# A change to a kernel

A Trainium2 kernel in Tile. Each change is traced through the code before it is run; then its result is given, and at the end why.

## The inputs

From the reference program:

~~~python
D_MODEL = 1024
BATCH = 1
SEQ = 256
DEPTH = 2
MLA_HEADS = 8
MLA_NOPE = 64
MLA_ROPE = 32
MLA_V = 64
Q_LORA = 384
KV_LORA = 256
ROPE_BASE = 10000.0
DSA_HEADS = 8
DSA_DIM = 64
IDX_HEADS = 8
IDX_DIM = 32
TOPK_MAX = 256
D_MIX = MLA_HEADS * MLA_V + DSA_HEADS * DSA_DIM
N_EXPERTS = 16
N_GROUPS = 4
EXPERTS_PER_GROUP = N_EXPERTS // N_GROUPS
TOP_K_EXPERTS = 2
GROUP_SCORE_K = 2
D_FF_EXPERT = 512
ALPHA = (2.0 * DEPTH) ** 0.25
BETA = (8.0 * DEPTH) ** -0.25
Q_BLOCK = 128
LN_EPS = 1e-5
RMS_EPS = 1e-6
SPLIT_SIZES = (Q_LORA, KV_LORA, MLA_ROPE, DSA_HEADS * DSA_DIM, DSA_DIM, DSA_DIM,
               IDX_HEADS * IDX_DIM, IDX_DIM, IDX_HEADS)
SPLIT_POINTS = tuple(int(v) for v in np.cumsum(SPLIT_SIZES)[:-1])
IN_COLS = int(sum(SPLIT_SIZES))
DSA_V_START = int(sum(SPLIT_SIZES[:5]))
N_A_LAYERS = DEPTH // 2
N_B_LAYERS = DEPTH - N_A_LAYERS
HG_HEADS = 8
HG_DIM = D_MODEL // HG_HEADS
HG_CHUNK = 32
SW_Q_HEADS = 16
SW_KV_HEADS = 4
SW_WINDOW = 128
REL_BUCKETS = 32
def setup_inputs(seed=0):
    out = dict(first_inputs(seed))
    for name, value in second_inputs(seed + 1).items():
        if name != "x":
            out[name + "_2"] = value
    return out
def setup_inputs(seed=0):
    import zlib
    import numpy as np
    out = dict(_drawn_inputs(seed))
    spreads = {}
    factors = {'q_norm_g': 8.0,
     'kv_norm_g': 8.0,
     'router_bias': 3.987,
     'hgrn_lb_logits_2': 4.801,
     'hgrn_gnorm_w_2': 30.892,
     'swa_sinks_2': 24.175,
     'rel_bias_2': 4.093,
     'ffn_conv_b_2': 8.0}
    for name, (base, spread) in spreads.items():
        noise = np.random.default_rng([zlib.crc32(name.encode()), seed]).standard_normal(out[name].shape)
        drawn = base * np.exp(spread * noise) if base else spread * noise
        out[name] = __import__('jax').numpy.asarray(drawn.astype(out[name].dtype))
    for name, factor in factors.items():
        out[name] = (out[name] * factor).astype(out[name].dtype)
    return out
~~~

## The kernel

This version passes the check below. Parts that the changes do not touch are left out, as marked.

~~~python
# ... lines 1 to 4 stand in the diff
from concourse import mybir
from concourse._compat import with_exitstack
F32 = mybir.dt.float32
F32R = mybir.dt.float32r
BF = mybir.dt.bfloat16
U32 = mybir.dt.uint32
I32 = mybir.dt.int32
AF = mybir.ActivationFunctionType
ALU = mybir.AluOpType
AX = mybir.AxisListType
D = 1024
T = 256
KD = D // 128
ALPHA = 4.0 ** 0.25
LN_EPS = 1e-5
RMS_EPS = 1e-6
# ... lines 21 to 28 stand in the diff
    c[:, C_ID:C_ID + 128] = np.eye(128)
    c[:, C_MGT:C_MGT + 128] = r[None, :] > r[:, None]
    c[:, C_IOTA:C_IOTA + 64] = np.arange(64)[None, :]
    half = 16
    inv = np.float32(10000.0) ** (-np.arange(half, dtype=np.float32) / np.float32(half))
    for b in range(2):
        ang = (np.arange(128, dtype=np.float32) + 128 * b)[:, None] * inv[None, :]
        o = C_ROPE + b * 48
# ... lines 37 to 45 stand in the diff
        al[1, h * 256:(h + 1) * 256] = -s * np.arange(256)
    al[0, 2048:] = np.arange(256)
    al[1, 2048:] = 1.0
    m = np.zeros((128, 8, 128), np.uint32)
    for i in range(7):
        cc = 1 << i
# ... lines 52 to 55 left out
    oh = np.zeros((33, 384), np.float32)
# ... lines 57 to 65 left out
    def k(s, k, t=slice(None)):
        return s.t[k // 4][:, k % 4, t]
class Whole:
    def __init__(s, tile):
        s.t = tile
    def k(s, k, t=slice(None)):
# ... lines 72 to 99 stand in the diff
        l = s.ws.tile([128, 1024], F32R, tag="wl", name="wl")
        f = lambda t: t[:, :k * n].rearrange("p (k n) -> p k n", k=k)
# ... lines 102 to 113 stand in the diff
        n = H.shape[1]
        for i, (w, x) in enumerate(((H, xh), (L, xh), (H, xl))):
            for k in range(n):
                s.mm(out, w[:, k], x.k(k), i == 0 and k == 0, i == 2 and k == n - 1)
    def mm_t(s, out, b, xh, xl, units):
        t = slice(b * 128, (b + 1) * 128)
        for j, (k0, H, L) in enumerate(units):
            for i, (x, w) in enumerate(((xh, H), (xh, L), (xl, H))):
                n = H.shape[1]
                for k in range(n):
                    s.mm(out, x.k(k0 + k, t), w[:, k], j == 0 and i == 0 and k == 0,
# ... lines 125 to 131 stand in the diff
    def consts(s):
        nc, A = s.nc, s.A
        s.xn = s.st.tile([128, 2, D], F32, name="xn")
        for b in range(2):
            nc.sync.dma_start(s.xn[:, b], A["x"][b * 128:(b + 1) * 128])
        c = s.cp.tile([128, C_N], F32, name="c")
        nc.scalar.dma_start(c, A["cst"])
        s.c = c
# ... lines 140 to 146 stand in the diff
        nc.vector.tensor_copy(s.mgtb, s.mgt)
# ... lines 148 to 174 stand in the diff
    def xT_part(s, src, b, q):
        p = s.pb("pt")
        for j in range(4):
            c = 4 * q + j
            s.tr(p[:, j * 128:(j + 1) * 128], src[:, c * 128:(c + 1) * 128])
        pv = p.rearrange("p (a t) -> p a t", a=4)
# ... lines 181 to 183 left out
        s.nc.vector.tensor_tensor(l, pv, h.bitcast(F32), op=ALU.subtract)
    def xT(s):
        s.xh, s.xl = s.new_xT()
        for b in range(2):
            for q in range(2):
                s.xT_part(s.xn[:, b], b, q)
    def load_gb(s, pool, g, b, tag="gb"):
        gb = pool.tile([128, 2, D], F32, tag=tag, name="gb")
        for i, v in ((0, g), (1, b)):
            s.nc.gpsimd.dma_start(gb[:, i], bass.AP(tensor=v.tensor, offset=v.offset, ap=[[0, 128], [1, D]]))
# ... lines 194 to 223 stand in the diff
        j = pool.tile([128, 384], F32, tag="rmsn", name="rmsj", bufs=2)
        nc.scalar.activation(j[:, :n], p, AF.Square, accum_out=m[:, 0:1])
        nc.scalar.activation(m[:, 1:2], m[:, 0:1], AF.Sqrt, scale=1.0 / n, bias=s.eps[:, 1:2])
        nc.vector.reciprocal(m[:, 2:3], m[:, 1:2])
# ... lines 228 to 239 left out
        nc.vector.tensor_tensor(dst, a, w, op=ALU.add)
    def attn_probs(s, score, scale, pool, bias=None, sink=None):
        nc = s.nc
        sm = pool.tile([128, 4, 8], F32, tag="sm", name="sm", bufs=3)
        mx, nm, su, rc = sm[:, 0], sm[:, 1], sm[:, 2], sm[:, 3]
        pp = {}
        for b in range(2):
            S = 128 * (b + 1)
# ... lines 248 to 280 left out
    def attn_out(s, pp, v, mh, ml, chunk0, pool, rev=False):
# ... lines 282 to 300 left out
    def mixer(s, li):
        nc, A = s.nc, s.A
        v = nc.vector
        xh, xl = s.xh, s.xl
        w = A["w_in"][li].rearrange("(k p) c -> p k c", p=128)
        qg = lambda k: s.col[:, 3 * li + k:3 * li + k + 1]
        kg = lambda k: s.col[:, 6 + 2 * li + k:7 + 2 * li + k]
# ... lines 308 to 318 stand in the diff
                s.split(H[:, :, 0:256], L[:, :, 0:256], rkv[:, k0:k0 + 2])
                s.split(H[:, :, 256:392], L[:, :, 256:392], rm[:, k0:k0 + 2, 64:200])
                units.append((k0, H, L))
# ... lines 322 to 327 stand in the diff
            ckl = mp.tile([128, 2, T], F32R, name="ckl")
            kT = mp.tile([96, 8, T], F32, tag="kT", name="kT")
# ... lines 330 to 356 left out
            pr = s.pb("pr")
            for b in range(2):
                s.tr(pr[0:32, b * 128:(b + 1) * 128], krn[:, b])
            v.tensor_copy(kT[64:96], pr[0:32, None, :T].to_broadcast([32, 8, T]))
# ... lines 361 to 369 stand in the diff
            for k in range(2):
                s.split(H[:, k], L[:, k], ru[:, 0, k], kg(k))
            for cb in range(4):
                p = s.pb()
                cs = slice(cb * 128, (cb + 1) * 128)
# ... lines 375 to 386 left out
            def index_scores(b):
                S = 128 * (b + 1)
                acc = mp.tile([128, S], F32, tag=f"acc{b}", name="acc")
                for r in range(4):
# ... lines 391 to 398 stand in the diff
                        h = r + 4 * a
                        if r == 0 and a == 0:
                            v.tensor_scalar(acc, rv[:, a], iw[:, b, h:h + 1], 0.0, op0=ALU.mult, op1=ALU.add)
                        else:
                            v.scalar_tensor_tensor(acc, rv[:, a], iw[:, b, h:h + 1], acc, op0=ALU.mult, op1=ALU.add)
# ... lines 404 to 406 left out
            def select_rounds(b, acc):
                S = 128 * (b + 1)
                dg = slice(b * 128, (b + 1) * 128)
                wk = mp.tile([128, S], F32, tag=f"wk{b}", name="wk")
                m8 = mp.tile([128, 8], F32, tag="m8", name="m8", bufs=4)
                src = acc
                for rd in range(N_KEEP // 8):
                    v.max(m8, src)
                    v.match_replace(wk, m8, src, BIG_NEG)
                    src = wk
# ... lines 417 to 452 left out
            def dsa_probs(g):
                def score(j, b, pv, S):
                    h, r = 4 * g + j, (j % 2) * 64
                    al = s.alb[r:r + 2]
                    return [lambda: s.mm(pv, s.negI, masks[b], True, False),
                            lambda: s.mm(pv, dqT[g][r:r + 64, j // 2, b * 128:(b + 1) * 128], dkT[r:r + 64, :S],
                                         False, False),
                            lambda: s.mm(pv, al[:, h * 256 + b * 128:h * 256 + (b + 1) * 128], al[:, 2048:2048 + S],
                                         False, True)]
# ... lines 462 to 467 stand in the diff
                for _ in range(n):
                    for g in sel:
                        next(g, None)
# ... lines 471 to 477 stand in the diff
                rd = s.raw3(8, 256, w[:, :, 672 + 256 * g:928 + 256 * g])
                for cb in range(2):
                    s.proj_w1(8, rd, xh, xl, cb, lambda _, p: nc.scalar.activation(dqT[g][:, cb], p, AF.Copy))
# ... lines 481 to 486 left out
            gb = s.load_gb(mp, A["ln1_g"][li], A["ln1_b"][li], "kT")
# ... lines 488 to 493 left out
    def down(s, mh, ml, w, nk, gb, col=None, out=None, hold=4, start=0, y=None):
        y = y or [[s.pa("y") for _ in range(2)] for _ in range(2)]
        wv = w.rearrange("(k p) c -> p k c", p=128)
# ... lines 497 to 523 left out
    def tr_hl(s, n, nch, h, l):
# ... lines 525 to 527 left out
        pv = p[:, :nch * 128].rearrange("p (a t) -> p a t", a=nch)
        s.nc.scalar.activation(h, pv, AF.Copy)
        s.nc.vector.tensor_tensor(l, pv, h.bitcast(F32), op=ALU.subtract)
    def proj_w(s, nk, r, xh, xl, ncb, evac):
        for cb in range(ncb):
            H, L = s.hl(nk, 128)
            s.split(H, L, r[:, :, cb * 128:(cb + 1) * 128])
# ... lines 535 to 541 stand in the diff
        f = lambda t: t.rearrange("p k (r n) -> p k r n", r=rep)
# ... lines 543 to 652 stand in the diff
        nc, A = s.nc, s.A
# ... lines 654 to 684 stand in the diff
                    if c % 2:
                        nc.scalar.activation(xt[:, c], p[:, :T], AF.Copy)
                    else:
                        v.tensor_copy(xt[:, c], p[:, :T])
                xTe[g] = xt
                p = s.pb("pgt")
                pg = s.pb("pgs")
# ... lines 692 to 698 stand in the diff
                for e in range(2):
                    r = slice(64 * e, 64 * e + 64)
                    v.tensor_copy(gs[r, 2 * g:2 * g + 2], pg[r, :4].rearrange("p (q e) -> p q e", e=2)[:, :, e])
            def gate_up(p):
                x = xTe[p // 2][:, :, (p % 2) * 128:(p % 2) * 128 + 128]
                ps = []
                for w, nm in ((A["w_gate"], "pgg"), (A["w_up"], "pgu")):
                    pt = s.pa(nm)
                    ps.append(pt)
                    wv = [w[li, 2 * p + e].rearrange("(k p) f -> p k f", p=128) for e in range(2)]
                    for k0 in (0, 4):
                        r = [s.raw3(4, 512, wv[e][:, k0:k0 + 4]) for e in range(2)]
                        for kk in range(4):
                            k = k0 + kk
                            for e in range(2):
# ... lines 714 to 720 stand in the diff
            def down(p, ac):
                pt = s.pb("pat")
                for c in range(4):
                    s.tr(pt[:, c * 128:(c + 1) * 128], ac[:, c * 128:(c + 1) * 128])
                aT = mp.tile([128, 4, 2, 64], F32, tag="aT", name="aT", bufs=2)
                v.tensor_copy(aT, pt.rearrange("p (c e s) -> p c e s", c=4, e=2))
                wv = [A["w_down"][li, 2 * p + e].rearrange("(k p) d -> p k d", p=128) for e in range(2)]
                po = [s.pb("pdn") for _ in range(2)]
                for k0 in (0, 2):
                    r = [s.raw3(2, D, wv[e][:, k0:k0 + 2]) for e in range(2)]
                    for kk in range(2):
                        k = k0 + kk
                        for dh in range(2):
# ... lines 734 to 770 stand in the diff
        w = A["hgrn_w_in_2"][0].rearrange("(k p) c -> p k c", p=128)
        xh, xl = s.xh, s.xl
        with ExitStack() as es:
            hp = es.enter_context(s.tc.tile_pool(name="hg", bufs=1))
            s.ws = es.enter_context(s.tc.tile_pool(name="ws", bufs=4))
            lv = hp.tile([128, 8, 128], U32, name="lv")
            nc.gpsimd.dma_start(lv, A["lvl"])
            gb = s.load_gb(hp, A["ln_mix_g_2"][0], A["ln_mix_b_2"][0])
# ... lines 779 to 794 left out
            def block(j, i, st):
# ... lines 796 to 801 left out
                Q, K, F = st["Q"], st["K"], st["F"]
# ... lines 803 to 819 left out
            def levels(j, st):
                Q, K, F = st["Q"], st["K"], st["F"]
# ... lines 822 to 886 left out
            for b in range(2):
                for q in range(2):
# ... lines 889 to 897 left out
                    sq = s.st.tile([128, D], F32, tag="res", name="sq", bufs=1)[:, :512]
# ... lines 899 to 903 left out
            for b in range(2):
# ... lines 905 to 907 left out
                for q in range(2):
                    g = G[:, b, 512 * q:512 * q + 512]
                    v.tensor_tensor(g, g, po[b, q], op=ALU.mult)
                    g4 = g.rearrange("p (h d) -> p h d", h=4)
# ... lines 912 to 915 left out
    def ffn(s, li, out=None):
        nc, A = s.nc, s.A
        v = nc.vector
        NB = 22
        w = A["ffn_w_in_2"][li].rearrange("(k p) c -> p k c", p=128)
        xh, xl = s.xh, s.xl
# ... lines 922 to 938 stand in the diff
            def conv(p, j, nm):
                c = fp.tile([128, T], F32, tag=nm, name=nm, bufs=3)
                nc.scalar.activation(c, p, AF.Identity, scale=cc[:, 2, j:j + 1], bias=cc[:, 3, j:j + 1])
                v.scalar_tensor_tensor(c[:, 1:], p[:, :T - 1], cc[:, 1, j:j + 1], c[:, 1:], op0=ALU.mult, op1=ALU.add)
                v.scalar_tensor_tensor(c[:, 2:], p[:, :T - 2], cc[:, 0, j:j + 1], c[:, 2:], op0=ALU.mult, op1=ALU.add)
                return c
            for j0 in range(0, NB, 2):
                ra = s.raw3(8, 256, w[:, :, j0 * 128:(j0 + 2) * 128])
                rb = s.raw3(8, 256, w[:, :, (NB + j0) * 128:(NB + j0 + 2) * 128])
# ... lines 948 to 961 left out
    def swa(s):
        nc, A = s.nc, s.A
        v = nc.vector
        xh, xl = s.xh, s.xl
# ... lines 966 to 986 stand in the diff
            wkv = A["shared_w_kv_2"].rearrange("(k p) c -> p k c", p=128)
            J = s.c[:, C_J:C_J + 128]
# ... lines 989 to 1041 left out
    for li in range(2):
# ... lines 1043 to 1048 left out
def kernel(**inputs):
# ... lines 1050 to 1055 left out
    A = {k: nc.dram_tensor("in_" + k, a.shape, mybir.dt.from_np(a.dtype), kind="ExternalInput").ap()
# ... lines 1057 to 1062 left out
~~~

## The check

Each version is built for the chip and then run in the instruction-level simulator with its race detector on. The run must end, and the outputs must be finite and agree with the reference within bounds. A version can fail by a data race, a semaphore race, a deadlock, NaN or inf, wrong values, a read of memory that it has not written, or a refusal by the build. The simulator fills memory that was never written with NaN and refuses most reads of bytes that still belong to an earlier tile. Tile gives a tile its slot at its first write; tiles of one tag take their slots in the order in which the code first writes them, while other ready work may be reordered; a deadlock over slots is found when the kernel is built.

## Change 1, to the kernel above

~~~diff
--- before.py
+++ after.py
@@ -1,4 +1,5 @@
 from contextlib import ExitStack
+import ml_dtypes
 import numpy as np
 import concourse.bass as bass
 import concourse.tile as tile
@@ -21,8 +22,8 @@
 NEG = -1e30
 BIG_NEG = -3e38
 N_KEEP = 64
-C_ID, C_MGT, C_IOTA, C_ROPE, C_EDESC, C_J = 0, 128, 256, 320, 416, 432
-C_N = 560
+C_ID, C_MGT, C_IOTA, C_ROPE, C_J = 0, 128, 256, 320, 416
+C_N = 544
 def host_constants():
     c = np.zeros((128, C_N), np.float32)
     r = np.arange(128)
@@ -37,9 +38,8 @@
         c[:, o:o + 16] = np.cos(ang)
         c[:, o + 16:o + 32] = -np.sin(ang)
         c[:, o + 32:o + 48] = np.sin(ang)
-    c[:, C_EDESC:C_EDESC + 16] = 16 - np.arange(16)[None, :]
     c[:, C_J:C_J + 128] = np.eye(128)[::-1]
-    al = np.zeros((2, 8 * 256 + 256), np.float32)
+    al = np.zeros((2, 8 * 256 + 256), ml_dtypes.bfloat16)
     for h in range(8):
         s = 8.0 * 2.0 ** -(h + 1)
         al[0, h * 256:(h + 1) * 256] = s
@@ -72,28 +72,32 @@
         return s.t[:, k, t]
 class Net:
     RING = 8
+    RING2 = 5
     def __init__(s, ctx, tc, A, dump=None):
         s.ctx, s.tc, s.nc, s.A, s.dump = ctx, tc, tc.nc, A, dump or {}
         e = ctx.enter_context
         s.cp = e(tc.tile_pool(name="cp", bufs=1))
         s.ring = e(tc.tile_pool(name="ring", bufs=s.RING))
+        s.ring2, s.turn = None, -1
+        s.after = []
         s.st = e(tc.tile_pool(name="st", bufs=1))
+        s.dr = e(tc.tile_pool(name="dr", bufs=1, space=bass.MemoryType.DRAM))
         s.ps = e(tc.tile_pool(name="ps", bufs=4, space=bass.MemoryType.PSUM))
         s.consts()
     def pa(s, name="pa"):
         return s.ps.tile([128, 512], F32, tag="pa", name=name)
     def pb(s, name="pb"):
         return s.ps.tile([128, 512], F32, tag="pb", name=name)
-    def raw(s, cols, *parts):
-        t = s.ring.tile([128, 2048], F32, tag="raw", name="raw")
-        v = t[:, :cols]
-        for view, src in parts:
-            s.nc.sync.dma_start(view(v), src)
-        return v
+    def raw(s):
+        pool = s.ring
+        if s.ring2 is not None:
+            s.turn += 1
+            if s.turn % (s.RING + s.RING2) >= s.RING:
+                pool = s.ring2
+        return pool.tile([128, 2048], F32, tag="raw", name="raw")
     def raw3(s, k, n, src):
-        t = s.ring.tile([128, 2048], F32, tag="raw", name="raw")
-        v = t[:, :k * n].rearrange("p (k n) -> p k n", k=k)
-        s.nc.sync.dma_start(v, src)
+        v = s.raw()[:, :k * n].rearrange("p (k n) -> p k n", k=k)
+        s.tc.keep_in_program_order(s.nc.sync.dma_start(v, src))
         return v
     def hl(s, k, n):
         h = s.ws.tile([128, 1024], F32R, tag="wh", name="wh")
@@ -102,12 +106,15 @@
         return f(h), f(l)
     def split(s, h, l, src, g=None):
         nc = s.nc
-        if g is None:
-            nc.scalar.activation(h, src, AF.Copy)
-            nc.vector.tensor_tensor(l, src, h.bitcast(F32), op=ALU.subtract)
-        else:
-            nc.scalar.activation(h, src, AF.Copy, scale=g)
-            nc.vector.scalar_tensor_tensor(l, src, g, h.bitcast(F32), op0=ALU.mult, op1=ALU.subtract)
+        with ExitStack() as es:
+            for ins in s.after[:1] and s.after.pop(0):
+                es.enter_context(s.tc.issue_after(ins))
+            if g is None:
+                nc.scalar.activation(h, src, AF.Copy)
+                nc.vector.tensor_tensor(l, src, h.bitcast(F32), op=ALU.subtract)
+            else:
+                nc.scalar.activation(h, src, AF.Copy, scale=g)
+                nc.vector.scalar_tensor_tensor(l, src, g, h.bitcast(F32), op0=ALU.mult, op1=ALU.subtract)
     def mm(s, out, lhsT, rhs, start, stop):
         s.nc.tensor.matmul(out, lhsT, rhs, start=start, stop=stop, skip_group_check=True)
     def mm_w(s, out, H, L, xh, xl):
@@ -125,7 +132,7 @@
                          j == len(units) - 1 and i == 2 and k == n - 1)
     def tr(s, out, in_):
         k = in_.shape[0]
-        s.nc.tensor.transpose(out, in_, s.ident[:k, :k])
+        return s.nc.tensor.transpose(out, in_, s.ident[:k, :k])
     def dbg(s, name, t):
         if name in s.dump:
             s.nc.gpsimd.dma_start(s.dump[name], t)
@@ -140,7 +147,7 @@
         s.ident = c[:, C_ID:C_ID + 128]
         s.mgt = c[:, C_MGT:C_MGT + 128]
         s.iota = c[:, C_IOTA:C_IOTA + 64]
-        s.edesc = c[:, C_EDESC:C_EDESC + 16]
+        s.xT()
         s.negI = s.cp.tile([128, 128], BF, name="negI")
         nc.vector.tensor_scalar(s.negI, s.ident, NEG, None, op0=ALU.mult)
         s.mgtb = s.cp.tile([128, 128], BF, name="mgtb")
@@ -148,27 +155,57 @@
         s.eps = s.cp.tile([128, 2], F32, name="eps")
         nc.vector.memset(s.eps[:, 0:1], LN_EPS)
         nc.vector.memset(s.eps[:, 1:2], RMS_EPS)
+    def more_consts(s):
+        nc, A = s.nc, s.A
         s.alb = s.cp.tile([66, 8 * 256 + 256], BF, name="alb")
-        with s.tc.tile_pool(name="tmp", bufs=1) as tp:
-            alf = tp.tile([66, 8 * 256 + 256], F32, name="alf")
-            for e in range(2):
-                nc.scalar.dma_start(alf[64 * e:64 * e + 2], A["alib"])
-                nc.vector.tensor_copy(s.alb[64 * e:64 * e + 2], alf[64 * e:64 * e + 2])
+        for e in range(2):
+            nc.gpsimd.dma_start(s.alb[64 * e:64 * e + 2], A["alib"])
         s.oneb = s.cp.tile([128, 128], BF, name="oneb")
         nc.vector.memset(s.oneb, 1.0)
         s.rb = s.cp.tile([128, 16], F32, name="rb")
         v = A["router_bias"]
-        nc.scalar.dma_start(s.rb, bass.AP(tensor=v.tensor, offset=v.offset, ap=[[0, 128], [1, 16]]))
+        nc.gpsimd.dma_start(s.rb, bass.AP(tensor=v.tensor, offset=v.offset, ap=[[0, 128], [1, 16]]))
         s.col = s.cp.tile([128, 32], F32, name="col")
         rows = s.cp.tile([32, 128], F32, name="rows")
-        nc.scalar.dma_start(rows[0:6], A["q_norm_g"].rearrange("l (k p) -> (l k) p", p=128))
-        nc.scalar.dma_start(rows[6:10], A["kv_norm_g"].rearrange("l (k p) -> (l k) p", p=128))
-        nc.scalar.dma_start(rows[10:26], A["hgrn_lb_logits_2"].rearrange("l (k p) -> (l k) p", p=128))
-        nc.scalar.dma_start(rows[26:27], A["hgrn_gnorm_w_2"])
+        nc.gpsimd.dma_start(rows[0:6], A["q_norm_g"].rearrange("l (k p) -> (l k) p", p=128))
+        nc.gpsimd.dma_start(rows[6:10], A["kv_norm_g"].rearrange("l (k p) -> (l k) p", p=128))
+        nc.gpsimd.dma_start(rows[10:26], A["hgrn_lb_logits_2"].rearrange("l (k p) -> (l k) p", p=128))
+        nc.gpsimd.dma_start(rows[26:27], A["hgrn_gnorm_w_2"])
         p = s.pb()
-        s.tr(p[:, :27], rows[:27])
-        nc.vector.tensor_copy(s.col[:, :27], p[:, :27])
-        s.xT()
+        keep = s.tc.keep_in_program_order
+        keep(s.tr(p[:, :27], rows[:27]))
+        keep(nc.vector.tensor_copy(s.col[:, :27], p[:, :27]))
+        rw = s.cp.tile([128, 8, 16], F32, name="rw")
+        nc.gpsimd.dma_start(rw, A["router_w"].rearrange("(k p) e -> p k e", p=128))
+        s.rwhl = s.cp.tile([128, 8, 32], F32R, name="rwhl")
+        h = s.rwhl[:, :, 0:16]
+        keep(nc.scalar.activation(h, rw, AF.Copy))
+        keep(nc.vector.tensor_tensor(s.rwhl[:, :, 16:32], rw, h.bitcast(F32), op=ALU.subtract))
+    def late_consts(s):
+        nc, A = s.nc, s.A
+        v = nc.vector
+        s.conv = s.cp.tile([128, 2, 4, 44], F32, name="conv")
+        t = s.raw()
+        row = t[:88, 0:512].rearrange("p (l i c) -> p l i c", l=2, i=2)
+        oh, rbt, rvec = t[:33, 512:896], t[:33, 896:912], t[:16, 1024:1408]
+        v.memset(rbt, NEG / 8.0)
+        for li in range(2):
+            cw = A["ffn_conv_w_2"][li].rearrange("w (k p) -> (w k) p", p=128)
+            cb = A["ffn_conv_b_2"][li].rearrange("(k p) -> k p", p=128)
+            nc.sync.dma_start(row[:, li, 0], cw[0:88])
+            nc.sync.dma_start(row[0:44, li, 1], cw[88:132])
+            nc.sync.dma_start(row[44:88, li, 1], cb)
+        nc.sync.dma_start(oh, A["boh"])
+        nc.sync.dma_start(rbt[:32], A["rel_bias_2"])
+        p = s.pb()
+        for i in range(4):
+            s.tr(p[:, i * 88:(i + 1) * 88], row[:, i // 2, i % 2])
+        v.tensor_copy(s.conv, p[:, :352].rearrange("p (l a k) -> p l a k", l=2, a=4))
+        p = s.pb()
+        s.mm(p[:16, :384], rbt, oh, True, True)
+        nc.scalar.activation(rvec, p[:16, :384], AF.Copy, scale=8.0)
+        s.rd = s.dr.tile([16, 384], F32, name="rd")
+        nc.scalar.dma_start(s.rd, rvec)
     def new_xT(s):
         return tuple(Halves([s.st.tile([128, 4, T], F32R, tag=n, name=n, bufs=3) for _ in range(2)])
                      for n in ("xh", "xl"))
@@ -194,30 +231,32 @@
         return gb
     def ln_block(s, y, b, gb, out=None):
         nc = s.nc
-        res = s.st.tile([128, D], F32, tag="res", name="res", bufs=1)
+        v = nc.vector
+        res = s.st.tile([128, D], F32, tag="res", name="res", bufs=1) if y else s.xn[:, b]
         st = s.st.tile([128, 2, 6], F32, tag="bst", name="bst", bufs=2)
         mv = s.st.tile([128, 4], F32, tag="mv", name="mv", bufs=2)
         for q in range(2):
-            r = res[:, q * 512:(q + 1) * 512]
-            if y is None:
-                r = s.xn[:, b, q * 512:(q + 1) * 512]
-            else:
-                nc.vector.scalar_tensor_tensor(r, s.xn[:, b, q * 512:(q + 1) * 512], ALPHA, y[q],
-                                               op0=ALU.mult, op1=ALU.add)
-            nc.vector.bn_stats(st[:, q], r)
-        nc.vector.bn_aggr(mv[:, 0:2], st)
-        nc.scalar.activation(mv[:, 2:3], mv[:, 1:2], AF.Sqrt, bias=s.eps[:, 0:1])
-        nc.vector.reciprocal(mv[:, 3:4], mv[:, 2:3])
-        for q in range(2):
             sl = slice(q * 512, (q + 1) * 512)
-            nc.vector.scalar_tensor_tensor(res[:, sl], (s.xn[:, b] if y is None else res)[:, sl], mv[:, 0:1], gb[:, 0, sl],
-                                           op0=ALU.subtract, op1=ALU.mult)
-            nc.vector.scalar_tensor_tensor(s.xn[:, b, sl], res[:, sl], mv[:, 3:4], gb[:, 1, sl],
+            if y:
+                v.scalar_tensor_tensor(res[:, sl], s.xn[:, b, sl], ALPHA, y[q], op0=ALU.mult, op1=ALU.add)
+            v.bn_stats(st[:, q], res[:, sl])
+        v.bn_aggr(mv[:, 0:2], st)
+        sq = nc.scalar.activation(mv[:, 2:3], mv[:, 1:2], AF.Sqrt, bias=s.eps[:, 0:1])
+        for q, eng in ((0, v), (1, nc.gpsimd)):
+            sl = slice(q * 512, (q + 1) * 512)
+            eng.scalar_tensor_tensor(s.xn[:, b, sl], res[:, sl], mv[:, 0:1], gb[:, 0, sl],
+                                     op0=ALU.subtract, op1=ALU.mult)
+        v.reciprocal(mv[:, 3:4], mv[:, 2:3])
+        for q, eng in ((0, v), (1, nc.gpsimd)):
+            sl = slice(q * 512, (q + 1) * 512)
+            ins = eng.scalar_tensor_tensor(s.xn[:, b, sl], s.xn[:, b, sl], mv[:, 3:4], gb[:, 1, sl],
                                            op0=ALU.mult, op1=ALU.add)
+            last = last if q else ins
             if out is None:
                 s.xT_part(s.xn[:, b], b, q)
             else:
                 nc.sync.dma_start(out[b * 128:(b + 1) * 128, sl], s.xn[:, b, sl])
+        s.after = [()] + [(sq.ins, last.ins)] * 4
     def rms(s, p, n, pool):
         nc = s.nc
         m = pool.tile([128, 4], F32, tag="rms", name="rms", bufs=4)
@@ -308,11 +347,13 @@
         with ExitStack() as es:
             mp = es.enter_context(s.tc.tile_pool(name="mp", bufs=1))
             s.ws = es.enter_context(s.tc.tile_pool(name="ws", bufs=4))
-            rkv = s.raw3(8, 256, w[:, :, 384:640])
-            rm = s.ring.tile([128, 2048], F32, tag="raw", name="raw")[:, :1600].rearrange("p (k n) -> p k n", k=8)
+            rkv = s.raw().rearrange("p (k n) -> p k n", k=8)
+            nc.sync.dma_start(rkv[:, 0:2], w[:, 0:2, 384:640])
+            rm = s.raw()[:, :1600].rearrange("p (k n) -> p k n", k=8)
             nc.sync.dma_start(rm[:, :, 0:128], w[:, :, 1184:1312])
             nc.sync.dma_start(rm[:, :, 128:160], w[:, :, 640:672])
             nc.sync.dma_start(rm[:, :, 160:200], w[:, :, 1568:1608])
+            nc.sync.dma_start(rkv[:, 2:8], w[:, 2:8, 384:640])
             units = []
             for k0 in range(0, 8, 2):
                 H, L = s.hl(2, 392)
@@ -322,6 +363,8 @@
             pk = [s.pa("pk") for _ in range(2)]
             for b in range(2):
                 s.mm_t(pk[b][:, :392], b, xh, xl, units)
+            if li == 0:
+                s.more_consts()
             iw = mp.tile([128, 2, 8], F32, name="iw")
             dv = mp.tile([128, 2, 64], F32, name="dv")
             ckh = mp.tile([128, 2, T], F32R, name="ckh")
@@ -361,9 +404,17 @@
             riq = s.raw3(8, 256, w[:, :, 1312:1568])
             iqT = mp.tile([128, 2, T], F32, tag="tq", name="iqT", bufs=2)
             s.proj_w(8, riq, xh, xl, 2, lambda cb, p: nc.scalar.activation(iqT[:, cb], p, AF.Copy))
-            ikT = mp.tile([128, T], F32, name="ikT")
-            s.proj_rep(rm[:, :, 160:192], 4, ikT)
-            ru = s.ring.tile([128, 2048], F32, tag="raw", name="raw").rearrange("p (a k n) -> p a k n", a=2, k=2)
+            ikT = mp.tile([128, 4, T], F32, name="ikT")
+            nc.gpsimd.memset(ikT, 0.0)
+            def ev_ik(p):
+                for r in range(4):
+                    q = slice(32 * r, 32 * r + 32)
+                    if r % 2:
+                        v.tensor_copy(ikT[q, r], p[q])
+                    else:
+                        nc.scalar.activation(ikT[q, r], p[q], AF.Copy)
+            s.proj_rep(rm[:, :, 160:192], 4, ev_ik)
+            ru = s.raw().rearrange("p (a k n) -> p a k n", a=2, k=2)
             nc.sync.dma_start(ru[:, 0], A["w_uk"][li].rearrange("(k p) c -> p k c", p=128))
             nc.sync.dma_start(ru[:, 1], A["w_uv"][li].rearrange("(k p) c -> p k c", p=128))
             H, L = s.hl(2, 512)
@@ -391,8 +442,7 @@
                     p = s.pb("px")
                     pv = p[:, :2 * S].rearrange("p (a s) -> p a s", a=2)
                     for a in range(2):
-                        q = slice(32 * r, 32 * r + 32)
-                        s.mm(pv[:, a], iqT[q, a, b * 128:(b + 1) * 128], ikT[q, :S], True, True)
+                        s.mm(pv[:, a], iqT[:, a, b * 128:(b + 1) * 128], ikT[:, r, :S], True, True)
                     rv = mp.tile([128, 2, S], F32, tag=f"p{b}", name="rel", bufs=4)
                     nc.scalar.activation(rv, pv, AF.Relu, scale=32.0 ** -0.5)
                     for a in range(2):
@@ -462,6 +512,8 @@
                 return s.attn_probs(score, 64.0 ** -0.5, mp)
             masks = {}
             qT0 = q_up(0)
+            if li == 0:
+                s.late_consts()
             accs = [index_scores(b) for b in range(2)]
             sel = [select_rounds(b, accs[b]) for b in range(2)]
             def rounds(n):
@@ -471,7 +523,7 @@
             pp0 = mla_probs(0, qT0)
             qT1 = q_up(1)
             dkT = mp.tile([128, T], F32, name="dkT")
-            s.proj_rep(rm[:, :, 0:64], 2, dkT)
+            s.proj_rep(rm[:, :, 0:64], 2, lambda p: nc.scalar.activation(dkT, p, AF.Copy))
             dqT = {}
             def dq(g):
                 dqT[g] = mp.tile([128, 2, T], F32, tag="tq", name="dqT", bufs=2)
@@ -535,7 +587,7 @@
             p = s.pb()
             s.mm_w(p[:, :T], H, L, xh, xl)
             evac(cb, p[:, :T])
-    def proj_rep(s, src, rep, dst):
+    def proj_rep(s, src, rep, evac):
         nc = s.nc
         n = src.shape[2]
         H, L = s.hl(8, 128)
@@ -543,110 +595,111 @@
         s.split(f(H), f(L), src[:, :, None, :].to_broadcast([128, 8, rep, n]))
         p = s.pb()
         s.mm_w(p[:, :T], H, L, s.xh, s.xl)
-        nc.scalar.activation(dst, p[:, :T], AF.Copy)
-    def router(s, mp, rg):
+        evac(p[:, :T])
+    def logits(s, b):
+        p = s.pb("plt")[:, :32]
+        t = slice(b * 128, (b + 1) * 128)
+        for k in range(8):
+            s.mm(p, s.xh.k(k, t), s.rwhl[:, k], k == 0, False)
+        for k in range(8):
+            s.mm(p[:, :16], s.xl.k(k, t), s.rwhl[:, k, 0:16], False, k == 7)
+        return p
+    def router(s, mp):
         nc = s.nc
         v = nc.vector
-        sc = mp.tile([128, 8, 128], F32R, name="rwh"), mp.tile([128, 8, 128], F32R, name="rwl")
-        H, L = sc
-        rw = mp.tile([128, 8, 16], F32, name="rw")
-        nc.gpsimd.dma_start(rw, s.A["router_w"].rearrange("(k p) e -> p k e", p=128))
-        f = lambda t: t.rearrange("p k (r n) -> p k r n", r=8)
-        s.split(f(H), f(L), rw[:, :, None, :].to_broadcast([128, 8, 8, 16]))
-        p = s.pb("plg")
-        s.mm_w(p[:, :T], H, L, s.xh, s.xl)
-        lgT = mp.tile([16, T], F32, name="lgT")
-        nc.scalar.activation(lgT, p[:16, :T], AF.Copy)
-        p = s.pb("plt")
+        s.after = []
+        R = mp.tile([128, 10, 32], F32, name="R")
+        aff, bi, va, t0, ov, ga, wk, sel = (R[:, i].rearrange("p (b e) -> p b e", b=2) for i in range(8))
+        b4 = lambda x: x.rearrange("p b (g e) -> p b g e", g=4)
+        b16 = lambda m: m[:, :, None].to_broadcast([128, 2, 16])
+        pick = R[:, 8].rearrange("p (a b k) -> p a b k", a=2, b=2)
+        m8 = R[:, 9].rearrange("p (a b k) -> p a b k", a=2, b=2)
+        gs = mp.tile([128, 3, 2, 8], F32, name="gsc")
+        sm = mp.tile([128, 3, 2], F32, name="sm")
+        v.memset(pick, -BIG_NEG)
+        v.memset(gs[:, 0], BIG_NEG)
         for b in range(2):
-            s.tr(p[:, b * 16:(b + 1) * 16], lgT[:, b * 128:(b + 1) * 128])
-        R = mp.tile([128, 12, 32], F32, name="R")
-        aff, bi, va, t0, t1, s1, sel, ga, ov = (R[:, i].rearrange("p (b e) -> p b e", b=2) for i in range(9))
-        sm = R[:, 9]
-        g4 = lambda x: x.rearrange("p b (g e) -> p (b g) e", g=4)
-        nc.scalar.activation(R[:, 0], p[:, :32], AF.Sigmoid)
-        rb = s.rb[:, None, :].to_broadcast([128, 2, 16])
-        v.tensor_tensor(bi, aff, rb, op=ALU.add)
-        pr = mp.tile([128, 8, 6], F32, name="pr")
-        b4 = g4(bi)
-        v.tensor_tensor(pr[:, :, 0:3], b4[:, :, 0:3], b4[:, :, 1:4], op=ALU.add)
-        v.tensor_tensor(pr[:, :, 3:5], b4[:, :, 0:2], b4[:, :, 2:4], op=ALU.add)
-        v.tensor_tensor(pr[:, :, 5:6], b4[:, :, 0:1], b4[:, :, 3:4], op=ALU.add)
-        gs, gp, gm = R[:, 10, 0:8], R[:, 10, 8:16], R[:, 10, 16:18]
-        v.tensor_reduce(gs, pr, axis=AX.X, op=ALU.max)
-        bg = lambda x: x.rearrange("p (b g) -> p b g", b=2)
-        v.tensor_reduce(gm, bg(gs), axis=AX.X, op=ALU.max)
-        v.tensor_tensor(bg(gp), bg(gs), gm[:, :, None].to_broadcast([128, 2, 4]), op=ALU.is_equal)
-        v.tensor_tensor(bg(gp), bg(gp), s.edesc[:, None, 0:4].to_broadcast([128, 2, 4]), op=ALU.mult)
-        v.tensor_reduce(gm, bg(gp), axis=AX.X, op=ALU.max)
-        v.tensor_tensor(bg(gp), bg(gp), gm[:, :, None].to_broadcast([128, 2, 4]), op=ALU.is_equal)
-        v.tensor_scalar(gp, gp, 1.0, 1e30, op0=ALU.subtract, op1=ALU.mult)
-        v.tensor_tensor(g4(va), b4, gp[:, :, None].to_broadcast([128, 8, 4]), op=ALU.add)
-        ed = s.edesc[:, None, :].to_broadcast([128, 2, 16])
-        b16 = lambda m: m[:, :, None].to_broadcast([128, 2, 16])
-        def first_max(dst, src, m):
-            v.tensor_reduce(m, src, axis=AX.X, op=ALU.max)
-            v.tensor_tensor(t0, src, b16(m), op=ALU.is_equal)
-            v.tensor_tensor(t0, t0, ed, op=ALU.mult)
-            v.tensor_reduce(m, t0, axis=AX.X, op=ALU.max)
-            v.tensor_tensor(dst, t0, b16(m), op=ALU.is_equal)
-        first_max(s1, va, sm[:, 0:2])
-        v.scalar_tensor_tensor(va, s1, -2e30, va, op0=ALU.mult, op1=ALU.add)
-        first_max(t1, va, sm[:, 2:4])
-        v.tensor_tensor(sel, s1, t1, op=ALU.add)
+            p = s.logits(b)
+            nc.scalar.activation(t0[:, b], p[:, 16:32], AF.Copy)
+            v.tensor_tensor(va[:, b], p[:, 0:16], t0[:, b], op=ALU.add)
+        nc.scalar.activation(aff, va, AF.Sigmoid)
+        v.tensor_tensor(bi, aff, s.rb[:, None, :].to_broadcast([128, 2, 16]), op=ALU.add)
+        pr = mp.tile([128, 2, 4, 6], F32, name="pr")
+        g = b4(bi)
+        v.tensor_tensor(pr[:, :, :, 0:3], g[:, :, :, 0:3], g[:, :, :, 1:4], op=ALU.add)
+        v.tensor_tensor(pr[:, :, :, 3:5], g[:, :, :, 0:2], g[:, :, :, 2:4], op=ALU.add)
+        v.tensor_tensor(pr[:, :, :, 5:6], g[:, :, :, 0:1], g[:, :, :, 3:4], op=ALU.add)
+        v.tensor_reduce(gs[:, 0, :, 0:4], pr, axis=AX.X, op=ALU.max)
+        def first(k, i, dst, src):
+            for b in range(2):
+                v.max(m8[:, i, b], src[:, b])
+            v.tensor_copy(pick[:, i, :, 0:k], m8[:, i, :, 0:k])
+            for b in range(2):
+                v.match_replace(dst[:, b], pick[:, i, b], src[:, b], 2 * NEG)
+        first(1, 0, gs[:, 1], gs[:, 0])
+        v.tensor_tensor(gs[:, 2], gs[:, 1], gs[:, 0], op=ALU.is_equal)
+        v.scalar_tensor_tensor(b4(va), gs[:, 2, :, 0:4, None].to_broadcast([128, 2, 4, 4]), NEG, g,
+                               op0=ALU.mult, op1=ALU.add)
+        first(2, 1, wk, va)
         selb = mp.tile([128, 2, 16], BF, name="selb")
-        v.tensor_copy(selb, sel)
+        v.tensor_tensor(selb, wk, va, op=ALU.not_equal)
+        v.tensor_tensor(sel, wk, va, op=ALU.not_equal)
         pk = s.pb("prk")
         for b in range(2):
             o = pk[:, b * 16:(b + 1) * 16]
             s.mm(o, s.mgtb, selb[:, b], True, b == 0)
             if b:
                 s.mm(o, s.oneb, selb[:, 0], False, True)
-        v.tensor_tensor(ga, sel, aff, op=ALU.mult)
-        v.tensor_reduce(sm[:, 4:6], ga, axis=AX.X, op=ALU.add)
-        v.reciprocal(sm[:, 6:8], sm[:, 4:6])
-        v.tensor_tensor(ga, ga, b16(sm[:, 6:8]), op=ALU.mult)
         v.tensor_scalar(t0, sel, -1000.0, 1000.0, op0=ALU.mult, op1=ALU.add)
         rs = bi
         v.tensor_tensor(rs, t0, pk[:, :32].rearrange("p (b e) -> p b e", b=2), op=ALU.add)
+        v.tensor_tensor(ga, sel, aff, op=ALU.mult)
+        v.tensor_reduce(sm[:, 0], ga, axis=AX.X, op=ALU.add)
+        v.reciprocal(sm[:, 1], sm[:, 0])
+        v.tensor_tensor(ga, ga, b16(sm[:, 1]), op=ALU.mult)
         pc = s.pb("pcnt")
         for b in range(2):
             s.mm(pc[:, :16], s.oneb, selb[:, b], b == 0, b == 1)
-        v.tensor_reduce(sm[:, 8:9], pc[:, :16], axis=AX.X, op=ALU.max)
+        v.tensor_reduce(sm[:, 2, 0:1], pc[:, :16], axis=AX.X, op=ALU.max)
         cnt = mp.tile([128, 1], I32, name="cnt")
-        v.tensor_copy(cnt, sm[:, 8:9])
+        v.tensor_copy(cnt, sm[:, 2, 0:1])
         return ga, ov, rs, cnt
     def overflow(s, li, ga, ov, rs, cnt):
         nc, A = s.nc, s.A
         v = nc.vector
         n = nc.values_load(cnt[0:1, 0:1], min_val=0, max_val=T, skip_runtime_bounds_check_because="a count of tokens")
+        buf = s.raw()
+        act, wt = (buf[:, i * 1024:(i + 1) * 1024] for i in range(2))
+        act = act.rearrange("p (k t) -> p k t", k=4)
+        wk = wt.rearrange("p (k f) -> p k f", k=8)
         with s.tc.If(n > 64), ExitStack() as es:
             op = es.enter_context(s.tc.tile_pool(name="ov", bufs=1))
             v.tensor_scalar(ov, rs, 64.0, None, op0=ALU.is_ge)
             v.tensor_tensor(ov, ov, ga, op=ALU.mult)
             rot = op.tile([128, 2, 16], F32, name="rot")
-            act = op.tile([128, 4, T], F32, name="act")
-            wd = op.tile([128, 4, D], F32, name="wd")
             with s.tc.For_i(0, 16) as e:
-                wv = [A[w][li, bass.ds(e, 1)].rearrange("o (k p) f -> p (o k) f", p=128) for w in ("w_gate", "w_up")]
                 for fb in range(4):
                     p = [s.pb("pog"), s.pb("pou")]
-                    for i in range(2):
-                        wt = op.tile([128, 8, 128], F32, tag="wt", name="wt", bufs=2)
-                        nc.sync.dma_start(wt, wv[i][:, :, fb * 128:(fb + 1) * 128])
+                    for i, w in enumerate(("w_gate", "w_up")):
+                        wv = A[w][li, bass.ds(e, 1)].rearrange("o (k p) f -> p (o k) f", p=128)
+                        nc.sync.dma_start(wk, wv[:, :, fb * 128:(fb + 1) * 128])
                         for k in range(8):
-                            s.mm(p[i][:, :T], wt[:, k], s.xh.k(k).bitcast(F32), k == 0, False)
-                            s.mm(p[i][:, :T], wt[:, k], s.xl.k(k).bitcast(F32), False, k == 7)
+                            s.mm(p[i][:, :T], wk[:, k], s.xh.k(k).bitcast(F32), k == 0, False)
+                            s.mm(p[i][:, :T], wk[:, k], s.xl.k(k).bitcast(F32), False, k == 7)
                     nc.scalar.activation(act[:, fb], p[0][:, :T], AF.Silu)
                     v.tensor_tensor(act[:, fb], act[:, fb], p[1][:, :T], op=ALU.mult)
-                nc.sync.dma_start(wd, A["w_down"][li, bass.ds(e, 1)].rearrange("o (k p) d -> p (o k) d", p=128))
+                p = [[s.pb("poy") for _ in range(2)] for _ in range(2)]
+                wd = A["w_down"][li, bass.ds(e, 1)].rearrange("o (k p) d -> p (o k) d", p=128)
+                for k in range(4):
+                    nc.sync.dma_start(wt, wd[:, k])
+                    for b in range(2):
+                        for q in range(2):
+                            s.mm(p[b][q], act[:, k, b * 128:(b + 1) * 128], wt[:, q * 512:(q + 1) * 512],
+                                 k == 0, k == 3)
                 for b in range(2):
                     for q in range(2):
-                        p = s.pb("poy")
-                        for k in range(4):
-                            s.mm(p, act[:, k, b * 128:(b + 1) * 128], wd[:, k, q * 512:(q + 1) * 512], k == 0, k == 3)
                         x = s.xn[:, b, q * 512:(q + 1) * 512]
-                        v.scalar_tensor_tensor(x, p, ov[:, b, 0:1], x, op0=ALU.mult, op1=ALU.add)
+                        v.scalar_tensor_tensor(x, p[b][q], ov[:, b, 0:1], x, op0=ALU.mult, op1=ALU.add)
                 v.tensor_copy(rot, ov)
                 v.tensor_copy(ov[:, :, 0:15], rot[:, :, 1:16])
     def moe(s, li):
@@ -654,31 +707,33 @@
         v = nc.vector
         with ExitStack() as es:
             mp = es.enter_context(s.tc.tile_pool(name="mo", bufs=1))
-            gb = s.load_gb(mp, A["ln2_g"][li], A["ln2_b"][li])
-            xnh = mp.tile([128, 2, D], F32R, name="xnh")
+            xnh = mp.tile([128, 2, D], F32R, tag="xnh", name="xnh")
             xnl = mp.tile([128, 2, D], F32R, name="xnl")
-            ga, ov, rs, cnt = s.router(mp, None)
-            for b in range(2):
-                s.split(xnh[:, b], xnl[:, b], s.xn[:, b])
-            for b in range(2):
-                nc.scalar.activation(s.xn[:, b], s.xn[:, b], AF.Copy, scale=ALPHA)
-            s.overflow(li, ga, ov, rs, cnt)
+            s.ring2 = es.enter_context(s.tc.tile_pool(name="ring2", bufs=s.RING2))
+            s.turn = -1
+            ga, ov, rs, cnt = s.router(mp)
+            for b in range(2):
+                nc.scalar.activation(xnh[:, b], s.xn[:, b], AF.Copy)
+                nc.gpsimd.tensor_tensor(xnl[:, b], s.xn[:, b], xnh[:, b].bitcast(F32), op=ALU.subtract)
+            for b in range(2):
+                nc.gpsimd.tensor_scalar(s.xn[:, b], s.xn[:, b], ALPHA, None, op0=ALU.mult)
+            mp2 = mp
             mp = es.enter_context(s.tc.tile_pool(name="mo2", bufs=1))
-            P = mp.tile([128, 2, 16, 64], F32R, name="P")
             PT = mp.tile([128, 8, T], F32R, name="PT")
             gs = mp.tile([128, 8], F32, name="gs")
             xTe = {}
             def slots(g):
                 es_ = slice(4 * g, 4 * g + 4)
+                P = mp.tile([128, 2, 4, 64], F32R, tag="P", name="P", bufs=2)
                 for b in range(2):
-                    v.tensor_tensor(P[:, b, es_], s.iota[:, None, :].to_broadcast([128, 4, 64]),
+                    v.tensor_tensor(P[:, b], s.iota[:, None, :].to_broadcast([128, 4, 64]),
                                     rs[:, b, es_, None].to_broadcast([128, 4, 64]), op=ALU.is_equal)
                 xt = mp.tile([128, 8, T], F32, tag="xTe", name="xTe", bufs=2)
                 for c in range(8):
                     p = s.pb("pg")
                     n = 0
                     for b in range(2):
-                        rhs = P[:, b, es_].rearrange("p e s -> p (e s)")
+                        rhs = P[:, b].rearrange("p e s -> p (e s)")
                         for src in (xnh, xnl):
                             s.mm(p[:, :T], src[:, b, c * 128:(c + 1) * 128], rhs, n == 0, n == 3)
                             n += 1
@@ -692,7 +747,7 @@
                 for q in range(2):
                     es2 = slice(4 * g + 2 * q, 4 * g + 2 * q + 2)
                     for b in range(2):
-                        pp = P[:, b, es2].bitcast(F32).rearrange("p e s -> p (e s)")
+                        pp = P[:, b, 2 * q:2 * q + 2].bitcast(F32).rearrange("p e s -> p (e s)")
                         s.tr(p[:, q * T + b * 128:q * T + (b + 1) * 128], pp)
                         s.mm(pg[:, 2 * q:2 * q + 2], pp, ga[:, b, es2], b == 0, b == 1)
                 nc.scalar.activation(PT[:, 2 * g:2 * g + 2], p.rearrange("p (q t) -> p q t", q=2), AF.Copy)
@@ -714,7 +769,7 @@
                                 s.mm(pt[e * 64:(e + 1) * 64], x[:, k, e * 64:(e + 1) * 64], r[e][:, kk],
                                      k == 0, k == 7)
                 sg = mp.tile([128, 512], F32, tag="sg", name="sg", bufs=2)
-                ac = mp.tile([128, 512], F32, tag="ac", name="ac", bufs=2)
+                ac = sg
                 nc.scalar.activation(sg, ps[0], AF.Silu)
                 v.scalar_tensor_tensor(ac, sg, gs[:, p:p + 1], ps[1], op0=ALU.mult, op1=ALU.mult)
                 return ac
@@ -734,37 +789,49 @@
                             for e in range(2):
                                 s.mm(po[dh][e * 64:(e + 1) * 64], aT[:, k, e], r[e][:, kk, dh * 512:(dh + 1) * 512],
                                      k == 0, k == 3)
-                oh = mp.tile([128, 2, 512], F32R, tag="oh", name="oh", bufs=2)
-                ol = mp.tile([128, 2, 512], F32R, tag="ol", name="ol", bufs=2)
+                oh, ol = (s.st.tile([128, 2, 512], F32R, tag=n, name=n, bufs=3) for n in ("xh", "xl"))
                 for dh in range(2):
                     s.split(oh[:, dh], ol[:, dh], po[dh])
                 return oh, ol
-            def combine(p, oh, ol, bs=(0, 1)):
-                for b in bs:
+            def spread(p, b, dh, py, oh, ol):
+                lhsT = PT[:, p, b * 128:(b + 1) * 128]
+                s.mm(py, lhsT, oh[:, dh], True, False)
+                s.mm(py, lhsT, ol[:, dh], False, True)
+            def add(b, dh, py):
+                x = s.xn[:, b, dh * 512:(dh + 1) * 512]
+                v.tensor_tensor(x, x, py, op=ALU.add)
+            def combine(p, oh, ol):
+                for b in range(2):
                     for dh in range(2):
                         py = s.pb("py")
-                        lhsT = PT[:, p, b * 128:(b + 1) * 128]
-                        s.mm(py, lhsT, oh[:, dh], True, False)
-                        s.mm(py, lhsT, ol[:, dh], False, True)
-                        x = s.xn[:, b, dh * 512:(dh + 1) * 512]
-                        v.tensor_tensor(x, x, py, op=ALU.add)
+                        spread(p, b, dh, py, oh, ol)
+                        add(b, dh, py)
             slots(0)
             acs, os_ = {}, {}
             for p in range(8):
                 acs[p] = gate_up(p)
                 if p % 2 == 0 and p < 6:
                     slots(p // 2 + 1)
+                if p == 1:
+                    s.overflow(li, ga, ov, rs, cnt)
                 if p >= 1:
                     os_[p - 1] = down(p - 1, acs.pop(p - 1))
                 if p >= 2:
                     combine(p - 2, *os_.pop(p - 2))
+            gb = s.load_gb(mp2, A["ln2_g"][li], A["ln2_b"][li], "xnh")
             os_[7] = down(7, acs.pop(7))
             combine(6, *os_.pop(6))
             s.xh, s.xl = s.new_xT()
             o = os_.pop(7)
-            for b in range(2):
-                combine(7, *o, bs=(b,))
+            py = [[s.pa("py") for _ in range(2)] for _ in range(2)]
+            for b in range(2):
+                for dh in range(2):
+                    spread(7, b, dh, py[b][dh], *o)
+            for b in range(2):
+                for dh in range(2):
+                    add(b, dh, py[b][dh])
                 s.ln_block(None, b, gb)
+            s.ring2 = None
     def hgrn(s):
         nc, A = s.nc, s.A
         v = nc.vector
@@ -922,17 +989,7 @@
         with ExitStack() as es:
             fp = es.enter_context(s.tc.tile_pool(name="ff", bufs=1))
             s.ws = es.enter_context(s.tc.tile_pool(name="ws", bufs=4))
-            cc = fp.tile([128, 4, 44], F32, name="cc")
-            rows = fp.tile([88, 2, 128], F32, name="crow")
-            cw = A["ffn_conv_w_2"][li].rearrange("w (k p) -> (w k) p", p=128)
-            cb_ = A["ffn_conv_b_2"][li].rearrange("(k p) -> k p", p=128)
-            nc.gpsimd.dma_start(rows[:, 0], cw[0:88])
-            nc.gpsimd.dma_start(rows[0:44, 1], cw[88:132])
-            nc.gpsimd.dma_start(rows[44:88, 1], cb_)
-            p = s.pb()
-            for i in range(2):
-                s.tr(p[:, i * 88:(i + 1) * 88], rows[:, i])
-            v.tensor_copy(cc, p[:, :176].rearrange("p (a k) -> p a k", a=4))
+            cc = s.conv[:, li]
             gb = s.load_gb(fp, A["ln_ffn_g_2"][li], A["ln_ffn_b_2"][li])
             gh = fp.tile([128, NB, T], F32R, name="gh")
             gl = fp.tile([128, NB, T], F32R, name="gl")
@@ -966,21 +1023,10 @@
         with ExitStack() as es:
             sp = es.enter_context(s.tc.tile_pool(name="sw", bufs=1))
             s.ws = es.enter_context(s.tc.tile_pool(name="ws", bufs=4))
-            dr = es.enter_context(s.tc.tile_pool(name="dr", bufs=1, space=bass.MemoryType.DRAM))
-            oh = sp.tile([33, 384], F32, name="oh")
-            nc.gpsimd.dma_start(oh, A["boh"])
-            rbt = sp.tile([33, 16], F32, name="rbt")
-            nc.gpsimd.dma_start(rbt[:32], A["rel_bias_2"])
-            v.memset(rbt[32:33], NEG / 8.0)
             sink = sp.tile([128, 16], F32, name="sink")
             sv = A["swa_sinks_2"]
             nc.gpsimd.dma_start(sink, bass.AP(tensor=sv.tensor, offset=sv.offset, ap=[[0, 128], [1, 16]]))
-            p = s.pb()
-            s.mm(p[:16, :384], rbt, oh, True, True)
-            rvec = sp.tile([16, 384], F32, name="rvec")
-            nc.scalar.activation(rvec, p[:16, :384], AF.Copy, scale=8.0)
-            rd = dr.tile([16, 384], F32, name="rd")
-            nc.gpsimd.dma_start(rd, rvec)
+            rd = s.rd
             bt = sp.tile([128, 16, T], F32, name="bt")
             nc.gpsimd.dma_start(bt, bass.AP(tensor=rd.tensor, offset=rd.offset, ap=[[1, 128], [384, 16], [1, T]]))
             gb = s.load_gb(sp, A["ln_mix_g_2"][1], A["ln_mix_b_2"][1])
~~~

### Trace

1. The diff, in order.
- Constants: C_EDESC goes, C_J moves to 416, C_N to 544; `al` becomes bfloat16.
- Net: RING2=5, `ring2`, `turn`, `after`, a DRAM pool `dr`; `raw()` returns a tile; `raw3` is kept in program order.
- `split` runs under `issue_after`; `tr` returns its instruction.
- `consts` calls `s.xT()` early; `more_consts` and `late_consts` build alb, rb, col, rwhl, conv, rd.
- `ln_block` runs in place on `xn`, with half 1 on GpSimd.
- mixer: `rkv` in two DMAs, `ikT` zero-padded to [128,4,T], evac callbacks.
- router: new logits, top-k by `max`/`match_replace`.
- overflow: tiles moved into one raw buffer, called at p==1.
- moe: ring2, P per group, `ac = sg`, oh/ol in tags xh/xl, gb in tag xnh, last spread into tag pa.
- ffn and swa take `s.conv` and `s.rd`.

2. Constants. C_ROPE is 320 and the two blocks of 48 end at 416, so C_J=416 does not overlap; 416+128=544. Are the alibi values exact in bf16? `s` is a power of two times integers below 256, which is 8 significant bits: exact. The host array and `s.alb` now share a dtype, so the DMA casts nothing. Only rows 0:2 and 64:66 are read, and both are written.

3. Does anything read a moved constant too early? `s.xT()` needs `s.ident`, `s.xn` and the pools st and ps; the pools are entered before `s.consts()` and ident is set two lines above. `s.col`, `s.alb` and `s.rb` are written by `more_consts`, placed after the pk matmuls. The splits into units before it pass no `g`. `rwhl` is first read in the router, later. Uses of `s.edesc` are gone from the printed router; omitted lines cannot be checked.

4. `late_consts`. Row layout: 88 partitions × (l,i,c)=512 columns. Slot (li,0) holds taps 0 and 1, slot (li,1) holds tap 2 in 0:44 and bias in 44:88; all 88 rows are written. Transpose i lands at i*88, i = 2l+i, so the copy viewed as (l a k) gives l*176 + a*44 + k. `cc[:, 3]` is the bias, as `conv` expects. `rbt` is memset over 33 rows, then DMA covers 32, leaving row 32 at NEG/8. The matmul is K=33, M=16, N=384 fp32: one bank. `rd` is written from the ACT queue and read by GpSimd in swa through a raw AP on `rd.tensor`. The earlier version also wrote then read this DRAM tile that way, and queue order could not have protected it: the Trainium skill's DMA page says two DMAs on one queue are not ordered. So the tile's dependency must be what orders it, and that does not depend on the queue.

5. `split` with `issue_after`. After an ln_block the list is [(), e, e, e, e]. Trip 1 pops () and adds nothing; trips 2 to 5 add edges to the Sqrt and the first DVE output; trip 6 sees []. Every edge points to an earlier instruction, so no cycle arises. The router clears the list.

6. `ln_block`. Is `xn` overwritten before its statistics are read? Both `bn_stats` calls precede the first write. With y None, res is `xn[:, b]` and the ops are elementwise in place. With y given, res is SBUF and PSUM `y[q]` is read only by `v`, so GpSimd never sees PSUM. `mv[:,3:4]` is written by `v.reciprocal` before either second op. `last` is bound at q=0.

7. `ikT`. Group r holds data only in partitions 32r..32r+31 of slice r; the GpSimd memset zeroes the rest first. A K=128 product therefore equals the old K=32 one. Start partitions 0, 32, 64, 96 match on input and output. ACT and DVE read one bank by turns; Tile serialises two engines within a tensor.

8. Router logits. Columns 0:16 receive xh·wh then xl·wh; columns 16:32 receive xh·wl. One start at k==0 clears the bank, later matmuls accumulate. Columns 16:32 never receive stop; the PSUM page says last_mm has no observable effect, and `skip_group_check` is set. The DVE add takes one PSUM input, t0 being SBUF.

9. Top-k. `gs[:,0]` is 8 wide, four scores and four at -3e38. `pick` is 3e38 except the first k. `first(1,…)`: one score becomes -2e30, so is_equal gives 0 there and 1 elsewhere; va = bi for the chosen group, about -1e30 otherwise. `first(2,…)` replaces two entries, so not_equal marks exactly two. Ties go to distinct occurrences. 3e38 matches nothing. The mask operand has strides 8,1,0: three free dims in a scalar_tensor_tensor. `proj_rep` already feeds three free dims to tensor_tensor; for this instruction the Trainium skill does not say. `rs = bi` is written after g's last use.

10. Overflow. `buf` is 2048 columns: act 4×256 and wt 1024, disjoint. wk, 8×128, shares wt with the down weights; Tile tracks both. Four `poy` tiles use all four pb slots, after pog/pou are drained. At p==1, `xn` has been scaled by ALPHA and no combine has run (first at p==2), so the sum is unchanged. Ring turn: gate_up(0) and gate_up(1) take turns 0..15, so buf is turn 16, 16%13=3: ring. Its earlier holders finish with gate_up(1). No cycle.

11. Tags xh/xl, 3 slots. The two input halves are last read in overflow, before down(0). down(0) takes the third slot; down(1) takes a released one; combine(0) frees another before down(2). At the end oh7 holds one slot, new_xT two, combine(6) having released oh6. Sizes agree at 4096 B. The four pa `py` tiles follow the last gate_up. `gb` takes xnh after slots(3) at p==4.

12. Space in moe, bytes per partition. cp 11232; ring 65536; st 37056; mo 18176; ring2 40960; mo2 = 8192+32+4096+16384+4096+4096 = 36896; ov 128. Sum 209984 against about 208 KiB: about 2,800 spare. In mixer, ikT adds 3072 and the constants about 2880; that total cannot be formed because the tiles of omitted lines are unknown.

13. GpSimd operands: `xnh`, `xn`, `res`, `gb` are all SBUF. An elementwise Pool chain touches the same partitions, so one Q7 core reads what it wrote.

14. Weighing: no step reached a failure. The riskiest new access is oh/ol in the xh/xl slots, closed by `s.overflow` standing before the first `down`. What remains is build refusal: mixer space, scalar_tensor_tensor on GpSimd or with three free dims. The forecast is a pass.

Verdict before the run: it passes the check (chance of passing: 76 in 100).

### Result

The version was refused by the build.

~~~text
ValueError: I-1455: Engine Pool is invalid for TensorScalarPtr instruction. Must be DVE. A scalar_tensor_tensor runs only on the Vector engine (DVE), and the compiler refuses the program. Use nc.vector.scalar_tensor_tensor
  line 1089, in tile_layers: n.mixer(li)
  line 545, in mixer: s.down(mh, ml, A["w_o"][li], 8, gb)
  line 575, in down: s.ln_block(y[tb], tb, gb, out)
  line 247, in ln_block: eng.scalar_tensor_tensor(s.xn[:, b, sl], res[:, sl], mv[:, 0:1], gb[:, 0, sl],
~~~

## Trying a fix

The message says that a `scalar_tensor_tensor` runs only on the Vector engine, while `ln_block` issues one on Pool. The loop `for q, eng in ((0, v), (1, nc.gpsimd)):` binds `eng` to GpSimd at q=1, so the first call under it, `(res - mv[:, 0:1]) * gb[:, 0, sl]`, is refused, reached from the mixer's `down`. The second loop has the same slip, `xn * mv[:, 3:4] + gb[:, 1, sl]`, and would be refused next. Step 14 listed this call as an open risk only. A repair that keeps half 1 on GpSimd has to give it a form that Pool accepts. Two plain `tensor_tensor` calls per loop, with the [128, 1] statistic broadcast along the columns, keep the half on GpSimd without any pointer scalar. The printed `nc.gpsimd.tensor_scalar` takes an immediate and no second tensor, so it is left.

~~~diff
--- before.py
+++ after.py
@@ -245,11 +245,19 @@
         for q, eng in ((0, v), (1, nc.gpsimd)):
             sl = slice(q * 512, (q + 1) * 512)
-            eng.scalar_tensor_tensor(s.xn[:, b, sl], res[:, sl], mv[:, 0:1], gb[:, 0, sl],
-                                     op0=ALU.subtract, op1=ALU.mult)
+            if q:
+                eng.tensor_tensor(s.xn[:, b, sl], res[:, sl], mv[:, 0:1].to_broadcast([128, 512]), op=ALU.subtract)
+                eng.tensor_tensor(s.xn[:, b, sl], s.xn[:, b, sl], gb[:, 0, sl], op=ALU.mult)
+            else:
+                eng.scalar_tensor_tensor(s.xn[:, b, sl], res[:, sl], mv[:, 0:1], gb[:, 0, sl],
+                                         op0=ALU.subtract, op1=ALU.mult)
         v.reciprocal(mv[:, 3:4], mv[:, 2:3])
         for q, eng in ((0, v), (1, nc.gpsimd)):
             sl = slice(q * 512, (q + 1) * 512)
-            ins = eng.scalar_tensor_tensor(s.xn[:, b, sl], s.xn[:, b, sl], mv[:, 3:4], gb[:, 1, sl],
-                                           op0=ALU.mult, op1=ALU.add)
+            if q:
+                eng.tensor_tensor(s.xn[:, b, sl], s.xn[:, b, sl], mv[:, 3:4].to_broadcast([128, 512]), op=ALU.mult)
+                eng.tensor_tensor(s.xn[:, b, sl], s.xn[:, b, sl], gb[:, 1, sl], op=ALU.add)
+            else:
+                ins = eng.scalar_tensor_tensor(s.xn[:, b, sl], s.xn[:, b, sl], mv[:, 3:4], gb[:, 1, sl],
+                                               op0=ALU.mult, op1=ALU.add)
             last = last if q else ins
             if out is None:
~~~

No `scalar_tensor_tensor` is left on Pool, and half 1 runs the same four operations in the same order on SBUF operands. No tile is added, so space is unchanged, and `last` still takes the Vector instruction of q=0. What remains is a fault hidden by the refusal: mixer space, the overflow buffer first written inside the `If`, or Pool's `tensor_scalar` in `moe`. The cure itself looks sound, so a pass is more likely than not. Chance of passing: 69 in 100.

The patched version was refused by the build.

~~~text
AssertionError: scalar_tensor_tensor: in0 lowers to [[48, 128], [8, 2], [1, 4], [0, 4]], which has 3 free dimensions of more than one element; the compiler back end takes at most two besides the partition dimension (contiguous dimensions merge: slice or rearrange the operand so that they do, or issue one scalar_tensor_tensor per outer index) (the compiler back end: "ScalarTensorTensor instruction requires 2D or 3D inputs")
  line 1114, in kernel: tile_layers(tc, A, out)
  line 1098, in tile_layers: n.moe(li)
  line 722, in moe: ga, ov, rs, cnt = s.router(mp)
  line 649, in router: v.scalar_tensor_tensor(b4(va), gs[:, 2, :, 0:4, None].to_broadcast([128, 2, 4, 4]), NEG, g,
~~~

### A second try, on top of the first

The first try's fault is gone: the build now gets past `ln_block` in the mixer to `s.router(mp)` in `moe`, and a second refusal that it hid shows. `gs` has 16 columns per first index, so slice 2 viewed as `gs[:, 2, :, 0:4, None]` and broadcast to [128, 2, 4, 4] has steps 8, 1 and 0. Taking 4 of 8 columns keeps b and group from merging, and step 0 does not merge with step 1. That makes three free dimensions, and `scalar_tensor_tensor` takes at most two. Step 9 read the strides as 8, 1, 0 but left the limit open. One call per b drops one dimension without copying: it leaves steps 1 and 0 on the mask, while `g` and `va` merge to 16 columns.

~~~diff
--- before.py
+++ after.py
@@ -647,6 +647,7 @@
         first(1, 0, gs[:, 1], gs[:, 0])
         v.tensor_tensor(gs[:, 2], gs[:, 1], gs[:, 0], op=ALU.is_equal)
-        v.scalar_tensor_tensor(b4(va), gs[:, 2, :, 0:4, None].to_broadcast([128, 2, 4, 4]), NEG, g,
-                               op0=ALU.mult, op1=ALU.add)
+        for b in range(2):
+            v.scalar_tensor_tensor(b4(va)[:, b], gs[:, 2, b, 0:4, None].to_broadcast([128, 4, 4]), NEG, g[:, b],
+                                   op0=ALU.mult, op1=ALU.add)
         first(2, 1, wk, va)
         selb = mp.tile([128, 2, 16], BF, name="selb")
~~~

Each call now has a mask of two free dimensions, 4 by 4, and covers the 16 columns of one b, so the two calls write all of `va` with the same values. The other printed operands of `scalar_tensor_tensor` have at most two free dimensions. One more instruction and no tile is added. The part not yet built is `overflow` with its raw buffer, the rings of `moe` and the later layers, so a third hidden fault remains possible. Chance of passing: 64 in 100.

The patched version passed the check.

The passing run confirms both repairs together; the patched version was not run on a chip. The patch cures both faults for the check. Half 1 stays on GpSimd, as the change intended, but each `scalar_tensor_tensor` there becomes two `tensor_tensor` calls with an intermediate result written to `xn`, and the router's mask takes two calls instead of one.

## Why change 1 failed

Two rules decide the case, both given by the build. The first is that a `scalar_tensor_tensor` runs only on the Vector engine; before the change `ln_block` issued both halves with `nc.vector.scalar_tensor_tensor`, which kept them legal.

The second is that, besides the partition dimension, a tensor input of that instruction may keep at most two free dimensions of more than one element after contiguous ones merge. The old router did the masking with `v.tensor_tensor(g4(va), b4, ...)`, another instruction, in a view that had already joined b and group into eight.

On a chip. The build refuses this version, so no program exists and nothing reaches a chip.

The trace in hindsight. Step 13 fell short by what it left out. It listed "`xnh`, `xn`, `res`, `gb` are all SBUF" and the order inside a Q7 core, which settles operand memory but not whether Pool accepts the instruction. Step 6 did the same with "so GpSimd never sees PSUM". What both say is true, but neither asks about the instruction itself. Step 14 then named "scalar_tensor_tensor on GpSimd" among the remaining risks, but no step tested it and it did not govern the forecast.

The printed lines gave cause for doubt: the old `ln_block` had every such call on `nc.vector`, and every other printed `scalar_tensor_tensor` is on the Vector engine.

Step 9's doubt was the second fault. It counted three free dimensions, but the comparison with `proj_rep` could not settle it, because that call feeds a `tensor_tensor`. Step 14 carried the doubt along and still forecast a pass.

The space sum of step 12 recounts to 209984 bytes, and the ring turn 16 of step 10 is right. Step 3 miscounts one distance: `s.ident` is set three lines above `s.xT()`, not two, which changes nothing in its argument.

To carry over. When a change moves an instruction from `nc.vector` to `nc.gpsimd`, check that Pool accepts that very instruction, apart from where its operands lie; `scalar_tensor_tensor` is Vector only. Wherever that instruction is used, count the free dimensions of more than one element in each tensor input: at most two may be left after merging.
